# A change to a kernel

A Trainium2 kernel in raw Bass. Each change is traced through the code before it is run; then its result is given, and at the end why.

## The inputs

From the reference program:

~~~python
D_MODEL = 2048
BATCH = 1
SEQ = 512
DEPTH = 1
N_MIXERS = 3
GRID_W = 64
BRANCH_W = D_MODEL
NORM_EPS = 1e-6
POOL_WINDOWS = (2, 4, 8, 16)
N_POOL_GROUPS = 4
POOL_GROUP_DIM = BRANCH_W // N_POOL_GROUPS
GLA_HEADS = 4
GLA_KEY_W = D_MODEL // 2
GLA_VAL_W = BRANCH_W
GLA_DK = GLA_KEY_W // GLA_HEADS
GLA_DV = GLA_VAL_W // GLA_HEADS
GLA_LOWRANK = 16
GLA_TAU = 16.0
GLA_CHUNK = 64
ATTN_HEAD_DIM = 128
ATTN_HEADS = BRANCH_W // ATTN_HEAD_DIM
ATTN_KV_HEADS = 4
ATTN_GROUP = ATTN_HEADS // ATTN_KV_HEADS
ATTN_Q_W = ATTN_HEADS * ATTN_HEAD_DIM
ATTN_KV_W = ATTN_KV_HEADS * ATTN_HEAD_DIM
ATTN_BLOCK = 128
ROPE_AXIS_DIM = ATTN_HEAD_DIM // 2
ROPE_THETA = 10000.0
HEAD_DIM = 64
A_Q_HEADS = 12
A_KV_HEADS = 4
A_GROUP = A_Q_HEADS // A_KV_HEADS
WINDOW = 128
BLOCK = 128
B_HEADS = 12
C_HEADS = 4
C_HEAD_DIM = 128
MEM_TOKENS = 256
N_BRANCHES = 3
A_WIDTH = A_Q_HEADS * HEAD_DIM
A_KV_WIDTH = A_KV_HEADS * HEAD_DIM
B_WIDTH = B_HEADS * HEAD_DIM
C_WIDTH = C_HEADS * C_HEAD_DIM
def setup_inputs(seed=0):
    out = dict(first_inputs(seed))
    for name, value in second_inputs(seed + 1).items():
        if name != "x":
            out[name + "_2"] = value
    return out
def setup_inputs(seed=0):
    import zlib
    import numpy as np
    out = dict(_drawn_inputs(seed))
    spreads = {}
    factors = {'b_mod': 4.053,
     'pool_scale': 2.941,
     'norm_gain_2': 8.0,
     'mem_norm_gain_2': 8.0,
     'q_gain_a_2': 8.0,
     'k_gain_a_2': 8.0,
     'sinks_a_2': 200.0,
     'q_gain_b_2': 8.0,
     'k_gain_b_2': 8.0,
     'q_gain_c_2': 8.0,
     'k_gain_c_2': 8.0}
    for name, (base, spread) in spreads.items():
        noise = np.random.default_rng([zlib.crc32(name.encode()), seed]).standard_normal(out[name].shape)
        drawn = base * np.exp(spread * noise) if base else spread * noise
        out[name] = __import__('jax').numpy.asarray(drawn.astype(out[name].dtype))
    for name, factor in factors.items():
        out[name] = (out[name] * factor).astype(out[name].dtype)
    return out
~~~

## The kernel

This version passes the check below. Parts that the changes do not touch are left out, as marked.

~~~python
from contextlib import ExitStack, contextmanager
import numpy as np
import concourse.bass as bass
from concourse import mybir
F32 = mybir.dt.float32
F32R = mybir.dt.float32r
ACT = mybir.ActivationFunctionType
ALU = mybir.AluOpType
P = 128
D = 2048
T = 512
KT = D // P
NB = T // P
MEM = 256
POOL_WINDOWS = (2, 4, 8, 16)
PAD = POOL_WINDOWS[-1] // 2
ROW = T + 2 * PAD
HEAD = 64
GROUPS = 3
HEADS_A, HEADS_B, HEADS_C = 12, 12, 4
EPS = 1e-6
NEG = -1e30
FAR = -1e36
STAGES = [("mem", 2 * HEADS_C), ("front", KT // 2), ("pool_u", KT // 2), ("group_a", 2), ("gate_a", KT // 2),
          ("group_b", 2), ("gate_b", KT // 2), ("pool_out", KT), ("gates_1", 3), ("forget", 1),
          ("b", 4 * HEADS_B // 2), ("a", 2 * (2 + 2 * GROUPS)), ("c", 2 * HEADS_C),
          ("gated", 4), ("branch", KT - 1), ("out", KT)]
FIRST = {}
_n = 0
for _name, _count in STAGES:
    FIRST[_name] = _n
    _n += _count
PANELS = _n
PAIRS = 3 * (KT - 2) // 2
PRODUCTS = 7 * PAIRS
HALF = T // 2
RING = 2 * HEADS_C + KT // 2
FRONT = KT // 2
# ... lines 39 to 45 stand in the diff
_n = 0
for _name, _count in [("b_mod", 3 * KT), ("pool_scale", KT), ("final_g", KT), ("norm_g", KT), ("mem_g", KT),
                      ("b_forget", 1), ("qg_a", 1), ("kg_a", 1), ("qg_b", 1), ("kg_b", 1), ("qg_c", 1),
                      ("kg_c", 1), ("sinks", HEADS_A)]:
    COLS[_name] = (_n, _n + _count)
    _n += _count
NCOLS = _n
CONST = {}
_n = 0
for _name, _count in [("ident", P), ("ones", P), ("blocks", P), ("causal", P), ("edges", 4 * 2 * PAD),
                      ("slopes", HEADS_A)]:
    CONST[_name] = (_n, _n + _count)
    _n += _count
NCONST = _n
def a_heads():
    return [GROUPS * (2 * c + hh) + g for c in range(2) for g in range(GROUPS) for hh in range(2)]
class Step:
    def __init__(self, register, first):
        self.register, self.first = register, first
@contextmanager
def steps(eng, first, end):
    with eng.Fori(first, end) as register:
        yield Step(register, first)
class At:
    def __init__(self, c, k=0, i=None):
        self.c, self.k, self.i = c, k, i
    def __add__(self, n):
        return At(self.c + n, self.k, self.i)
    def __sub__(self, n):
        return At(self.c - n, self.k, self.i)
    def times(self, m):
        return At(self.c * m, self.k * m, self.i)
    def half(self):
        assert self.k % 2 == 0
        return At(self.c // 2, self.k // 2, self.i)
    def parity(self):
        assert self.k % 2 == 0
        return self.c % 2
    def value(self):
        return self.c if self.i is None else self.i.register * self.k + self.c
    def lowest(self):
        return self.c if self.i is None else self.i.first * self.k + self.c
    def positive(self):
        assert self.i is None or self.lowest() > 0
        return self.lowest() > 0
    def pick(self, size=1):
        return slice(self.c, self.c + size) if self.i is None else bass.ds(self.value(), size)
ONE = 1
def program(nc, stream, wmod, cvec, xT, memT, cols_in, const_in, dist_in, x_store, c_store, mkv_store, sig_store, silu_store, out):
    ctx = ExitStack()
    with ctx:
        def sem(name):
            return ctx.enter_context(nc.semaphore(name))
        KB = 1024
# ... lines 100 to 108 left out
        at_x1, at_x2, at_x3 = region(64 * KB), region(64 * KB), region(32 * KB)
# ... lines 110 to 116 left out
        x1_hi = sb("x1_hi", [P, KT, T], F32R, at_x1)
        x1_lo = sb("x1_lo", [P, KT, T], F32R, at_x1 + 32 * KB)
        x2_hi = sb("x2_hi", [P, KT, T], F32R, at_x2)
        x2_lo = sb("x2_lo", [P, KT, T], F32R, at_x2 + 32 * KB)
        x3 = sb("x3", [P, KT, T], F32, at_x3)
        pw_raw = [sb(f"pw_raw{n}", [P, 8 * P], F32, at_x3 + 4 * KB * n) for n in range(6)]
        w_sum = [sb(f"w_sum{n}", [P, 8 * P], F32, at_x3 + 4 * KB * n) for n in (6, 7)]
# ... lines 124 to 126 left out
            cat[0] += (size + 31) // 32 * 32
            assert cat[0] <= at_scratch
            return sb(name, shape, dt, at)
        ident = keep("ident", [P, P], F32, 512)
        ones = keep("ones", [P, P], F32, 512)
        blocks = keep("blocks", [P, P], F32, 512)
        edges = keep("edges", [P, 4, 2 * PAD], F32, 256)
        slopes = keep("slopes", [P, HEADS_A], F32, 48)
        causal = keep("causal", [P, P], F32, 512)
        cols = keep("cols", [P, NCOLS], F32, 4 * NCOLS)
        mod = keep("mod", [P, 3 * KT], F32, 4 * 3 * KT)
        hn_g = keep("hn_g", [P, KT], F32, 4 * KT)
        g_sq = keep("g_sq", [P, KT], F32, 4 * KT)
        mod_part = keep("mod_part", [P, 4], F32, 16)
        neg_max = keep("neg_max", [P, 8], F32, 32)
        den = keep("den", [P, 8], F32, 32)
        rden = keep("rden", [P, 8], F32, 32)
        sink_exp = keep("sink_exp", [P, 8], F32, 32)
        sink_col = keep("sink_col", [P, 2], F32, 8)
        neg_sink = keep("neg_sink", [P, 2], F32, 8)
        arrived = keep("arrived", [P, 8], F32, 32)
        def col(name, n=None):
            a, b = COLS[name]
            if n is None:
                return cols[:, a:b]
            return cols[:, (n + a).pick()] if isinstance(n, At) else cols[:, a + n:a + n + 1]
        tmp = sb("tmp", [P, 2, T], F32, at_scratch)
        var = sb("var", [P, T], F32, at_scratch + 4 * KB)
        rs = sb("rs", [P, T], F32, at_scratch + 6 * KB)
        rs_sq = sb("rs_sq", [P, T], F32, at_scratch + 8 * KB)
        urow = sb("urow", [P, ROW], F32, at_scratch + 4 * KB)
        wsum = [sb(f"wsum{n}", [P, ROW], F32, at_scratch + 4 * KB + (n + 1) * 4 * ROW) for n in range(2)]
        at_upper = at_scratch + 4 * KB + 3 * 4 * ROW
        r_x = sb("r_x", [P, T], F32, at_upper)
        sig0 = sb("sig0", [P, T], F32, at_upper)
        turn = [sb("turn0", [P, T], F32, at_scratch + 2 * KB), sb("turn1", [P, T], F32, at_upper)]
        c_rows = sb("c_rows", [P, D], F32, at_upper + 2 * KB)
        sq_a = sb("sq_a", [P, T], F32, at_upper)
        sq_b = sb("sq_b", [P, T], F32, at_scratch + 4 * KB)
        sum_a = sb("sum_a", [P, T], F32, at_scratch + 6 * KB)
        sum_b = sb("sum_b", [P, T], F32, at_scratch + 8 * KB)
        r_one = sb("r_one", [P, T], F32, at_upper + 8 * KB)
        r_both = sb("r_both", [P, T], F32, at_upper + 6 * KB)
        x_in = sb("x_in", [P, 2, T], F32, at_scratch)
        gate_sig = sb("gate_sig", [P, 3, T], F32, at_upper)
        sig_back = [gate_sig, sb("sig_back1", [P, 3, T], F32, at_scratch)]
        part = [sb("part0", [P, T], F32, at_upper + 6 * KB), sb("part1", [P, T], F32, at_scratch + 8 * KB)]
        later_terms = sb("later_terms", [P, HALF], F32, at_scratch)
        pair_sum = sb("pair_sum", [P, T], F32, at_upper)
        logits = [sb(f"logits{n}", [P, T], F32, at_upper + 2 * KB * (n + 1)) for n in range(2)]
# ... lines 177 to 183 stand in the diff
        memn_hi = sb("memn_hi", [P, KT, MEM], F32R, at_x1 + 16 * KB)
        x_squares = sb("x_squares", [P, 4, 2 * T], F32, at_x1 + 32 * KB)
        mem_raw = sb("mem_raw", [P, KT, MEM], F32, at_x1 + 48 * KB)
        memn_lo = sb("memn_lo", [P, KT, MEM], F32R, at_x1 + 48 * KB)
        mem_plain = sb("mem_plain", [P, 2, MEM], F32, at_w)
        mem_out = sb("mem_out", [P, 2, MEM], F32, at_w + 2 * KB)
        msrc0 = sb("msrc0", [P, MEM], F32, at_w + 4 * KB)
        r_mem = sb("r_mem", [P, MEM], F32, at_scratch + 3 * KB)
        q_t = sb("q_t", [P, T], F32, at_x2)
        k_t = sb("k_t", [P, T], F32, at_x2 + 2 * KB)
        v_n = sb("v_n", [P, NB, P], F32, at_x2 + 4 * KB)
        z_exp = sb("z_exp", [P, T], F32, at_x2 + 6 * KB)
        z_t = sb("z_t", [P, T], F32, at_x2 + 8 * KB)
        msrc = sb("msrc", [P, T], F32, at_x2 + 10 * KB)
        probs = sb("probs", [P, 2, 10 * P], F32, at_x2 + 12 * KB)
        probs_t = sb("probs_t", [P, 2, 10 * P], F32, at_x2 + 22 * KB)
        neg_c = sb("neg_c", [P, 2, T], F32, at_x2 + 32 * KB)
        bias_a = sb("bias_a", [P, 2, 2 * P], F32, at_x2 + 36 * KB)
        dist_a = sb("dist_a", [P, 2 * P], F32, at_x2 + 38 * KB)
        zero_c = sb("zero_c", [P, MEM], F32, at_x2 + 39 * KB)
        plain = sb("plain", [P, T], F32, at_x2 + 46 * KB)
        square_hi = sb("square_hi", [P, T], F32R, at_x2 + 48 * KB)
        square_lo = sb("square_lo", [P, T], F32R, at_x2 + 50 * KB)
        blocks_r = sb("blocks_r", [P, P], F32R, at_x2 + 52 * KB)
        ones_r = sb("ones_r", [P, P], F32R, at_x2 + 52 * KB + 512)
        f_a = sb("f_a", [P, T], F32, at_x2 + 40 * KB)
        f_b = sb("f_b", [P, T], F32, at_x2 + 42 * KB)
        f_c = sb("f_c", [P, T], F32, at_x2 + 44 * KB)
        bank = [ctx.enter_context(nc.psum_tensor(f"bank{n}", [P, T], F32)) for n in range(8)]
        acc = bank[0:2]
        score = bank[2:4]
        attend = bank[2:6]
        ctx_out = bank[6]
        misc = bank[7]
        terms, row_1, third, row_2 = bank[2], bank[3], bank[4], bank[5:8]
        consts_loaded, cols_loaded = sem("consts_loaded"), sem("cols_loaded")
        mem_loaded = [sem(f"mem_part{n}_loaded") for n in range(4)]
        c_loaded, dist_loaded = sem("c_loaded"), sem("dist_loaded")
        x_loaded = [sem(f"x_part{n}_loaded") for n in range(4)]
        front_loaded = [sem(f"front_raw{n}_loaded") for n in range(4)]
        c_ready, c_spread = sem("c_silu_ready"), sem("c_silu_spread")
# ... lines 225 to 231 stand in the diff
        xr_ready, scale_ready, shift_ready = sem("xr_ready"), sem("scale_ready"), sem("shift_ready")
        mem_square_ready, mem_sum_full = sem("mem_square_ready"), sem("mem_sum_full")
        memn_hi_ready, memn_ready = sem("memn_high_ready"), sem("memn_ready")
        mem_plain_ready = sem("mem_plain_ready")
        hs_hi, hs_ready = sem("hs_high_ready"), sem("hs_ready")
        turn_made, h_hi, h_ready = sem("turn_made"), sem("h_high_ready"), sem("h_ready")
        hn_hi = sem("hn_high_ready")
        yz_hi, y_hi = sem("yz_high_ready"), sem("y_high_ready")
        acc_free = [sem(f"acc{n}_free") for n in range(2)]
        msrc_ready, misc_full, misc_free = sem("msrc_ready"), sem("misc_full"), sem("misc_free")
        mem_k_ready, mem_v_ready, mem_out_stored = sem("mem_k_ready"), sem("mem_v_ready"), [sem(f"mem_out{n}_stored") for n in range(2)]
        urow_zeroed, urow_ready, urow_used = sem("urow_zeroed"), sem("urow_ready"), sem("urow_used")
        sig_ready, sig_used = sem("sig_ready"), sem("sig_used")
        pooled_made, pooled_hi, pooled_ready = sem("pooled_made"), sem("pooled_high_ready"), sem("pooled_ready")
        group_ready = sem("group_result_ready")
        yg_made, yg_hi, yg_ready = sem("yg_made"), sem("yg_high_ready"), sem("yg_ready")
        x_in_loaded = [sem(f"x_in{n}_loaded") for n in range(2)]
        x1_ready, sq_ready, sq_added = sem("x1_ready"), sem("square_ready"), sem("square_added")
        sums_full = sem("sums_full")
        hn_ready = sem("hn_ready")
        x1_stored = [sem(f"x1_pair{n}_stored") for n in range(KT // 2)]
        b11_made, t_made, t_hi, t_ready = sem("b11_made"), sem("t_sums_made"), sem("t_high_ready"), sem("t_split")
        pw_loaded = [sem(f"pw_raw{n}_loaded") for n in range(6)]
        w_sum_made, pw_hi_ready, pw_lo_ready = sem("w_sum_made"), sem("pw_hi_ready"), sem("pw_lo_ready")
        product_done, term_copied = sem("product_done"), sem("first_term_copied")
        second_made, third_made, fourth_made = sem("second_sum_made"), sem("third_sum_made"), sem("fourth_sum_made")
        row_read, logits_made, sig_made = sem("row_read"), sem("logits_made"), sem("sigmoid_made")
        sig_stored = [sem(f"sigmoid{n}_stored") for n in range(2)]
        sig_loaded = [sem(f"sigmoids{n}_loaded") for n in range(2)]
        f_abs, f_ln, c_neg_ready, c_stored = sem("f_abs_ready"), sem("f_ln_ready"), sem("c_neg_ready"), sem("c_stored")
        neg_c_loaded = [sem(f"neg_c{n}_loaded") for n in range(2)]
        k_loaded, v_loaded = sem("k_loaded"), sem("v_loaded")
        q_ready, k_ready, v_ready = sem("q_ready"), sem("k_ready"), sem("v_ready")
        plain_ready, square_hi_ready = sem("plain_ready"), sem("square_hi_ready")
        sums_of_ones_ready = sem("blocks_and_ones_rounded")
        z_made, z_exp_ready = sem("z_made"), sem("z_exp_ready")
        f_raw_ready = sem("f_raw_ready")
        score_full, score_read = sem("score_full"), sem("score_read")
        exp_done, sink_done = sem("exp_done"), sem("sink_exp_done")
        probs_ready, turned_full, turned_copied = sem("probs_ready"), sem("turned_full"), sem("turned_copied")
        pv_done, ctx_free = sem("pv_done"), sem("ctx_free")
        yz_ready, gate_made, gsig_ready = sem("yz_split"), sem("gate_made"), sem("gate_sig_ready")
        y_ready, y_split = sem("y_ready"), sem("y_split")
        x_back_loaded = [sem(f"x_back{n}_loaded") for n in range(2)]
        result_ready, result_stored = sem("result_ready"), [sem(f"result{n}_stored") for n in range(2)]
        from_one = [*acc_free, ctx_free, misc_free, misc_full, pv_done, *result_stored,
                       score_read, sig_used, turned_copied]
        TOTAL = 4 * PANELS
        def load_panel(sp, g):
            srcs = [stream[g.pick(), :, half * 8 * P:(half + 1) * 8 * P].rearrange("a p n -> p (a n)") for half in range(2)]
# ... lines 282 to 289 left out
        def split_hi(act, t):
# ... lines 291 to 300 left out
            if (s - 3).positive():
                act.wait_ge(w_used, (s - 3).value())
# ... lines 303 to 317 left out
        def panel(pe, g, r, x_hi, x_lo, between=None, tokens=T, ready=None):
            pe.wait_ge(acc_free[r.parity()], (r.half() + ONE).value())
            for q in range(4):
# ... lines 321 to 329 left out
                mm.then_inc(w_used, 1)
# ... lines 331 to 484 left out
        def act_window(act, w):
            at = w.attention
            for s in range(8):
# ... lines 488 to 492 left out
                if s == 0 and w.prev == "f":
                    act.wait_ge(w_used, t.value())
# ... lines 495 to 516 left out
        def dve_gate(dve, r, t, b):
            dve.wait_ge(w_used, t.value())
# ... lines 519 to 571 left out
        def dve_window(dve, w):
            at = w.attention
            before = acc[(w.r - 1).parity()]
            for s in range(8):
# ... lines 576 to 584 left out
                if s == 0 and w.prev == "v":
                    dve.wait_ge(w_used, t.value())
# ... lines 587 to 589 left out
                if s == 0 and w.prev == "z":
                    dve.wait_ge(w_used, t.value())
# ... lines 592 to 609 left out
                if s == 4 and w.first != "gate":
                    dve.wait_ge(w_used, t.value())
# ... lines 612 to 731 left out
        def _(sp):
# ... lines 733 to 739 left out
            def mod_rows(m):
                k = (KT + m if m < KT else m - KT if m < 2 * KT else m) * P
                if MOD_BEFORE[m] is not None:
                    sp.wait_ge(wmod_used, MOD_BEFORE[m] + 1)
                sp.dma_start(wmod_sb[MOD_SLOT[m]][:, :], wmod[k:k + P, :]).then_inc(wmod_loaded[MOD_SLOT[m]], 16)
# ... lines 745 to 779 left out
            for g in range(RING + 7, FIRST["pool_out"] + 1):
                load_panel(sp, At(g))
            for m in range(KT):
                load_panel(sp, At(FIRST["pool_out"] + 1 + m))
# ... lines 784 to 790 left out
            def load_factor(l, i=None):
# ... lines 792 to 794 left out
                elif a == 0:
                    sp.wait_ge(w_sum_made, ((pair - 2).times(4) + 4).value())
                elif a == 1:
                    sp.wait_ge(pw_lo_ready, ((pair - 2).times(7) + 7).value())
                elif a == 2:
# ... lines 800 to 845 left out
        def _(pe):
# ... lines 847 to 874 left out
            for j in range(4):
                pe.wait_ge(hs_ready, 4 * (j + 1))
                for o in range(FRONT):
# ... lines 878 to 887 left out
                    mm.then_inc(w_used, 1)
            for i in range(KT // 2):
                panel(pe, At(FIRST["pool_u"] + i), At(RESULT["pool_u"] + i), x1_hi, x1_lo)
            def group(grp, g, r):
                pe.wait_ge(pooled_ready, 4 * grp + 4)
                for q in range(4):
# ... lines 894 to 898 left out
                    mm.then_inc(w_used, 1)
            for grp in range(2):
                group(grp, FIRST["group_a"] + grp, RESULT["group_a"] + 4 * grp)
            for j in range(4):
                pe.wait_ge(h_ready, 4 * (j + 1))
                for o in range(FRONT):
# ... lines 905 to 910 left out
                    mm.then_inc(w_used, 1)
# ... lines 912 to 915 left out
            g, r = FIRST["pool_out"], RESULT["pool_out"]
# ... lines 917 to 967 left out
            def branches(g, r, ready=None):
                tiles = HEADS_A * HEAD // P, HEADS_B * HEAD // P, HEADS_C
                ends = [sum(tiles[:n + 1]) for n in range(3)]
                for q in range(4):
# ... lines 972 to 981 left out
                    mm.then_inc(w_used, 1)
# ... lines 983 to 997 left out
        def _(act):
# ... lines 999 to 1062 left out
            def u_out(n):
                if n < FRONT:
                    act.wait_ge(hs_ready, KT)
                    act.wait_ge(w_used, 4 * FIRST["front"] + 3 * FRONT + n + 1)
                    source = bank[n]
                else:
                    act.wait_ge(w_used, 4 * (FIRST["pool_u"] + n - FRONT + 1))
# ... lines 1070 to 1096 left out
            def group_out(n):
                g, r = (FIRST["group_a"], RESULT["group_a"]) if n < 8 else (FIRST["group_b"] - 2, RESULT["group_b"] - 8)
                act.wait_ge(w_used, 4 * g + n + 1)
                nc.scalar.activation(x3[:, n, :], acc[(r + n) % 2][:, :], ACT.Copy, scale=col("pool_scale", n)).then_inc(group_ready, 1)
                act.drain().then_inc(acc_free[(r + n) % 2], 1)
            def gate_sigmoid(n):
                act.wait_ge(w_used, 4 * FIRST["gate_a"] + 3 * FRONT + n + 1 if n < FRONT else 4 * (FIRST["gate_b"] + n - FRONT + 1))
# ... lines 1104 to 1176 left out
            def token_sums_hi(k):
                if k == 0:
                    act.wait_ge(w_used, 4 * FIRST["gates_1"])
# ... lines 1180 to 1209 left out
            for m in range(KT):
                for s in range(4):
                    split_hi(act, At(4 * (FIRST["pool_out"] + m) + s))
# ... lines 1213 to 1224 left out
            for s in range(12):
# ... lines 1226 to 1244 left out
                if s == 10:
                    act.wait_ge(w_used, 4 * FIRST["forget"] - 2)
# ... lines 1247 to 1249 left out
            act.wait_ge(w_used, 4 * FIRST["forget"])
# ... lines 1251 to 1318 left out
        def _(dve):
# ... lines 1320 to 1329 left out
            def mod_column(m):
                slot = MOD_SLOT[m]
                dve.wait_ge(wmod_loaded[slot], 16 * (MOD_NTH[m] + 1))
                nc.vector.memset(arrived[:, slot % 8:slot % 8 + 1], 0.0)
                nc.vector.tensor_tensor_reduce(out=wmod_sb[slot][:, :], in0=wmod_sb[slot][:, :], in1=c_rows[:, :], scale=1.0,
                                               scalar=0.0, op0=ALU.mult, op1=ALU.add,
                                               accum_out=mod_part[:, m % 4:m % 4 + 1]).then_inc(wmod_used, 1)
            def mod_biases(m, count, plus):
                dve.drain()
                at = [KT, 0, 2 * KT][m // KT] + m % KT
                a, b = COLS["b_mod"]
                return nc.vector.scalar_tensor_tensor(mod[:, at:at + count], mod_part[:, m % 4:m % 4 + count], plus,
                                                      cols[:, a + at:a + at + count], ALU.add, ALU.add)
# ... lines 1343 to 1364 left out
            def mem_result(n):
                dve.wait_ge(w_used, 4 * n)
# ... lines 1367 to 1392 left out
            for n in range(2 * HEADS_C):
                for s in range(4):
# ... lines 1395 to 1410 left out
                    if 1 <= n <= 4 and s == 1:
                        mod_column(n - 1)
                    if n == 4 and s == 1:
                        mod_biases(0, 4, 1.0).then_inc(scale_ready, 1)
# ... lines 1415 to 1428 left out
            for j in range(4):
                for o in range(FRONT):
                    split_lo(dve, At(4 * FIRST["front"] + FRONT * j + o))
                    if j < 3 and o < 4:
                        scale_rows(4 * (j + 1) + o)
                        mod_column(4 * (j + 1) + o)
                    if j < 3 and o == 3:
                        mod_biases(4 * (j + 1), 4, 1.0).then_inc(scale_ready, 1)
# ... lines 1437 to 1439 left out
                    if j == 3 and o in (1, 3, 5, 7):
                        mod_column(KT + o // 2)
            mod_biases(KT, 4, 0.0).then_inc(shift_ready, 1)
# ... lines 1443 to 1474 left out
            def turned(k):
                dve.wait_ge(w_used, 4 * (FIRST["group_a"] - 1) + k // 4 + 1)
# ... lines 1477 to 1489 left out
                    dve.drain().then_inc(acc_free[n % 2], 1)
                dve.wait_ge(group_ready, n + 1)
                nc.vector.tensor_tensor(tmp[:, 1, :], tmp[:, 1, :], x3[:, n, :], ALU.mult).then_inc(yg_made, 1)
            def yg_low(n):
                dve.wait_ge(yg_hi, n + 1)
                nc.vector.tensor_tensor(x2_lo[:, n, :], tmp[:, 1, :], x2_hi[:, n, :].bitcast(F32),
                                        ALU.subtract).then_inc(yg_ready, 1)
            for i in range(KT // 2):
                for s in range(4):
                    split_lo(dve, At(4 * (FIRST["pool_u"] + i) + s))
                    if s in (0, 2) and i < 6:
                        mod_column(KT + 4 + 2 * i + s // 2)
                        if s == 2 and i % 2 == 1:
                            mod_biases(KT + 2 + 2 * i, 4, 0.0).then_inc(shift_ready, 1)
                    if s == 1:
                        window_sums(i)
                        window_mean(i)
                    if s == 3:
                        pooled_low(i)
                    if i == KT // 2 - 1 and s == 3:
                        turned(0)
                        turned(1)
            for i in range(2):
                for s in range(4):
                    split_lo(dve, At(4 * (FIRST["group_a"] + i) + s))
                    h_low(4 * i + s)
                    dve.drain()
                    turned(2 + 4 * i + s)
            for i in range(KT // 2):
                for s in range(4):
                    split_lo(dve, At(4 * (FIRST["gate_a"] + i) + s))
                    if i < 2:
                        h_low(8 + 4 * i + s)
                    if 4 * i + s < 6:
                        dve.drain()
                        turned(10 + 4 * i + s)
                    if s == 1:
                        window_sums(8 + i)
                        window_mean(8 + i)
                    if i == 6 and s in (2, 3):
                        yg_low(s - 2)
                    if i == 6 and s in (1, 2):
                        gated(s - 1)
                    if s == 3:
                        pooled_low(8 + i)
            for i in range(2):
                for s in range(4):
                    split_lo(dve, At(4 * (FIRST["group_b"] + i) + s))
                    n = 2 + 4 * i + s
                    if 2 < n <= FRONT:
# ... lines 1540 to 1552 stand in the diff
                        yg_low(7 + i)
            def residual(m):
                r = RESULT["pool_out"] + m
                dve.wait_ge(w_used, 4 * (FIRST["pool_out"] + m + 1))
                dve.wait_ge(x_in_loaded[m % 2], 16 * (m // 2 + 1))
                nc.vector.scalar_tensor_tensor(x3[:, m, :], acc[r % 2][:, :], mod[:, 2 * KT + m:2 * KT + m + 1],
                                               x_in[:, m % 2, :], ALU.mult, ALU.add).then_inc(x1_ready, 1)
                dve.drain().then_inc(acc_free[r % 2], 1)
            def normed_low(m):
                dve.wait_ge(hn_hi, m + 1)
                nc.vector.scalar_tensor_tensor(x1_lo[:, m, :], x3[:, m, :], hn_g[:, m:m + 1],
                                               x1_hi[:, m, :].bitcast(F32), ALU.mult, ALU.subtract).then_inc(hn_ready, 1)
            def sums(m):
                square = (sq_a, sq_b)[m % 2]
                dve.drain()
                dve.wait_ge(sq_ready, m + 1)
                if m == 0:
                    nc.vector.tensor_copy(sum_a[:, :], square[:, :])
                    nc.vector.tensor_scalar(sum_b[:, :], square[:, :], g_sq[:, :1], None, ALU.mult).then_inc(sq_added, 1)
                else:
                    nc.vector.tensor_tensor(sum_a[:, :], sum_a[:, :], square[:, :], ALU.add)
                    nc.vector.scalar_tensor_tensor(sum_b[:, :], square[:, :], g_sq[:, m:m + 1], sum_b[:, :],
                                                   ALU.mult, ALU.add).then_inc(sq_added, 1)
            def token_sums(k, half):
                one, two = x3[:, 2 * k, :], x3[:, 2 * k + 1, :]
                g_one, g_two = hn_g[:, 2 * k:2 * k + 1], hn_g[:, 2 * k + 1:2 * k + 2]
                dve.drain()
                if half == 0:
                    dve.wait_ge(b11_made, k + 1)
                    dve.wait_ge(x1_stored[k], 32)
                    nc.vector.scalar_tensor_tensor(one[:, HALF:], one[:, HALF:], g_one, one[:, :HALF], ALU.mult, ALU.subtract)
                    dve.drain()
                    nc.vector.scalar_tensor_tensor(two[:, HALF:], two[:, HALF:], g_two, one[:, HALF:], ALU.mult, ALU.subtract)
                else:
                    nc.vector.scalar_tensor_tensor(two[:, :HALF], two[:, :HALF], g_two, two[:, HALF:], ALU.mult, ALU.subtract)
                    nc.vector.tensor_tensor(one[:, :HALF], two[:, HALF:], one[:, :HALF], ALU.subtract)
                    dve.drain().then_inc(t_made, 1)
            def two_tiles(x, k):
                return x[:, 2 * k:2 * k + 2, :].rearrange("p a t -> p (a t)")
            def token_sums_lo(k):
                dve.wait_ge(t_hi, k + 1)
                nc.vector.tensor_tensor(two_tiles(x2_lo, k), two_tiles(x3, k), two_tiles(x2_hi, k).bitcast(F32),
                                        ALU.subtract).then_inc(t_ready, 1)
            def factor_lo(f):
                if not f.exists():
                    return
                dve.drain()
                source = raw_of(f, {0: 0, 1: 1, 6: 3}[f.o])[0] if f.o in (0, 1, 6) else w_sum[f.o % 2]
                dve.wait_ge(pw_hi_ready, (f.n + 1).value())
                nc.vector.tensor_tensor(pw_lo[f.slot][:, :], source[:, :], pw_hi[f.slot][:, :].bitcast(F32),
# ... lines 1603 to 1615 left out
            def first_row(pair):
                dve.drain()
                dve.wait_ge(product_done, (pair.times(7) + 5).value())
                dve.wait_ge(sig_stored[0], (pair + 2).times(16).value())
                nc.vector.tensor_tensor(logits[0][:, :], pair_sum[:, :], row_1[:, :], ALU.add).then_inc(row_read, 1)
                logits_of(0)
            def second_row(pair, j):
                dve.drain()
                dve.wait_ge(product_done, (pair + 1).times(7).value())
                dve.wait_ge(sig_stored[1], (pair + 1).times(16).value())
                term = later_terms[:, :].unsqueeze(1).broadcast_to([P, 2, HALF])
                nc.vector.tensor_tensor(logits[1][:, :].rearrange("p (a t) -> p a t", a=2), term,
                                        row_2[j][:, :].rearrange("p (a t) -> p a t", a=2), ALU.add).then_inc(row_read, 1)
                logits_of(1)
            def plain_gate(b):
                r = RESULT["gates_1"] + b
                dve.wait_ge(w_used, 4 * (FIRST["gates_1"] + b + 1))
                if b == 2:
                    dve.wait_ge(sig_stored[0], 16)
                nc.vector.tensor_tensor(logits[b % 2][:, :], acc[r % 2][:, :], r_both[:, :], ALU.mult).then_inc(logits_made, 1)
                dve.drain().then_inc(acc_free[r % 2], 1)
            def dve_product(l, i=None):
                f = Factor(l, i)
                if f.o == 6 and Factor(l + 1, i).exists():
                    weight_sum(Factor(l + 3, i))
                if f.o in (0, 1, 2):
                    weight_sum(Factor(l + 3, i))
                if f.o == 3 and f.pair.positive():
                    second_row(f.pair - 1, (f.j - 1) % 3)
                if f.o == 3 and not f.pair.positive():
                    plain_gate(2)
                if f.o == 4:
                    dve.wait_ge(product_done, (f.pair.times(7) + 4).value())
                    dve.wait_ge(term_copied, (f.pair + 1).value())
                    nc.vector.tensor_tensor(later_terms[:, :], pair_sum[:, :HALF], terms[:, HALF:], ALU.add).then_inc(second_made, 1)
                    dve.drain()
                    nc.vector.tensor_tensor(pair_sum[:, HALF:], later_terms[:, :], row_2[f.j][:, HALF:], ALU.add).then_inc(fourth_made, 1)
                if f.o == 5:
                    first_row(f.pair)
                if f.o == 6:
                    dve.drain()
                    dve.wait_ge(product_done, (f.pair.times(7) + 6).value())
                    nc.vector.tensor_tensor(later_terms[:, :], later_terms[:, :], third[:, :HALF], ALU.add).then_inc(third_made, 1)
                factor_lo(Factor(l + 2, i))
            for m in range(KT):
                for s in range(4):
                    split_lo(dve, At(4 * (FIRST["pool_out"] + m) + s))
                    if m >= 3 and m % 2 == 1 and s in (1, 2):
                        token_sums((m - 3) // 2, s - 1)
                    if m == 0 and s == 0:
# ... lines 1666 to 1671 stand in the diff
                        normed_low(m - 1)
                    if m > 0 and s == 3:
                        sums(m - 1)
            g = FIRST["gates_1"]
            for s in range(12):
                if s < 9:
                    split_lo(dve, At(4 * g + s))
                if s == 0:
                    residual(KT - 1)
                if s == 1:
                    normed_low(KT - 1)
                    sums(KT - 1)
                if s in (2, 3):
                    token_sums_lo(s - 2)
                if s == 3:
                    dve.wait_ge(sums_full, 2)
                    variance(score[0][:, :], T, D)
                    rstd_newton(dve, r_one[:, :], T, At(6))
                    nc.vector.scalar_tensor_tensor(var[:, :], score[1][:, :], 1.0 / D, r_one[:, :], ALU.mult, ALU.mult)
                    dve.drain().then_inc(score_read, 1)
                    nc.vector.tensor_tensor(var[:, :], var[:, :], r_one[:, :], ALU.mult)
                    dve.drain()
                    nc.vector.tensor_scalar(var[:, :], var[:, :], EPS, None, ALU.add).then_inc(var_ready, 1)
                if s == 4:
                    token_sums(KT // 2 - 1, 0)
                    token_sums(KT // 2 - 1, 1)
                    norms_end(dve)
                if s == 5:
                    plain_gate(0)
                    token_sums_lo(2)
                if 6 <= s < 10:
                    token_sums_lo(s - 3)
                if s == 10:
                    token_sums_lo(KT // 2 - 1)
                    plain_gate(1)
                    factor_lo(Factor(0))
                if s == 11:
                    weight_sum(Factor(2))
                    factor_lo(Factor(1))
            for l in range(21):
                dve_product(l)
            with steps(dve, 1, PAIRS // 3 - 1) as i:
                for l in range(21):
                    dve_product(l, i)
            for l in range(PRODUCTS - 21, PRODUCTS):
                dve_product(l)
            for t in range(3):
                split_lo(dve, At(4 * FIRST["forget"] - 3 + t))
            for s in range(4):
                split_lo(dve, At(4 * FIRST["forget"] + s))
# ... lines 1722 to 1731 left out
            def branch(n, b, slot, loaded):
# ... lines 1733 to 1739 left out
                dve.wait_ge(w_used, (t + (b + 2)).value())
# ... lines 1741 to 1771 left out
                    if s == 3:
                        low_part(n - 1, x1_hi, x1_lo, y_hi, y_split)
            branch_beat(At(1), 1, At(1), (0, None))
            with steps(dve, 0, KT // 2 - 1) as i:
                branch_beat(At(2, 2, i), 0, At(1, 1, i), (1, At(1, 1, i)))
                branch_beat(At(3, 2, i), 1, At(2, 1, i), (0, At(1, 1, i)))
            branch(At(KT - 1), 2, 1, At(KT // 2))
            dve.drain()
            low_part(At(KT - 1), x1_hi, x1_lo, y_hi, y_split)
            def finish(n):
                rr = n + RESULT["out"]
                back = x_back[:, n.parity(), :]
                dve.wait_ge(x_back_loaded[n.parity()], ((n.half() + 1).times(16)).value())
                nc.vector.scalar_tensor_tensor(back, back, col("final_g", n), r_one[:, :], ALU.mult, ALU.mult)
                dve.drain()
                dve.wait_ge(w_used, (n + FIRST["out"] + 1).times(4).value())
                dve.wait_ge(result_stored[n.parity()], (n.half().times(16) + ONE).value())
                nc.vector.tensor_tensor(result[:, n.parity(), :], acc[rr.parity()][:, :], back,
                                        ALU.add).then_inc(result_ready, 1)
                dve.drain().then_inc(acc_free[rr.parity()], 1)
            def out_beat(n, peeled=False):
                for s in range(4):
                    split_lo(dve, (n + FIRST["out"]).times(4) + s)
                    if s == 0 and not peeled:
                        finish(n - 1)
            out_beat(At(0), peeled=True)
            out_beat(At(1))
            with steps(dve, 1, KT // 2 - 1) as i:
                for slot in range(2):
                    out_beat(At(slot, 2, i))
            out_beat(At(KT - 2))
            out_beat(At(KT - 1))
            finish(At(KT - 1))
        @block.gpsimd
        def _(pool):
            for name, dst in (("ident", ident), ("blocks", blocks), ("slopes", slopes)):
                a, b = CONST[name]
                pool.dma_start(dst[:, :], const_in[:, a:b]).then_inc(consts_loaded, 16)
            a, b = CONST["edges"]
            pool.dma_start(edges[:, :, :].rearrange("p a b -> p (a b)"), const_in[:, a:b]).then_inc(consts_loaded, 16)
            a, b = CONST["causal"]
            pool.dma_start(causal[:, :], const_in[:, a:b]).then_inc(consts_loaded, 16)
            pool.wait_ge(c_ready, 1)
            pool.dma_start(silu_store, c_rows[:1, :]).then_inc(c_spread, 16)
            pool.wait_ge(c_spread, 16)
            pool.dma_start(c_rows[:, :], silu_store.to_broadcast([P, D])).then_inc(c_copied, 16)
            for i in range(2 * HEADS_C):
                if i < HEADS_C:
                    pool.wait_ge(mem_k_ready, i + 1)
                else:
# ... lines 1822 to 1833 stand in the diff
                pool.wait_ge(sig_made, (m + 1).value())
                pool.dma_start(sig_store[n.pick(), b, :, :].rearrange("a p t -> p (a t)"),
                               logits[slot][:, :]).then_inc(sig_stored[slot], 16)
            for b in range(3):
                sigmoid_store(At(b), At(1), b, b % 2)
            with steps(pool, 0, PAIRS // 3) as i:
                for b in range(3):
                    for e in range(2):
                        sigmoid_store(At(3 + 2 * b + e, 6, i), At(2 + e, 2, i), b, e)
            pool.wait_ge(c_neg_ready, 1)
            pool.dma_start(c_store, f_a[:HEADS_B, :]).then_inc(c_stored, 16)
            pool.wait_ge(c_stored, 16)
            forget_rows(pool, At(0))
            windows(pool, pool_window)
def panels(w):
    k, n = w.shape
    return w.reshape(k // P, P, n // P, P).transpose(2, 1, 0, 3).reshape(n // P, P, k)
def weight_stream(inputs):
    w_in = inputs["w_in_2"][0]
    sizes = [HEADS_A * HEAD, HEADS_A * HEAD // GROUPS, HEADS_A * HEAD // GROUPS, HEADS_A * HEAD] + \
        [HEADS_B * HEAD] * 4 + [HEADS_B, HEADS_C * P, HEADS_C * P, 3 * D]
    qa, ka, va, za, qb, kb, vb, zb, fb, qc, zc, gates = np.split(w_in, np.cumsum(sizes)[:-1], axis=1)
    order = np.concatenate([np.arange(HEAD * h, HEAD * h + HEAD) for h in a_heads()])
    qa, za = panels(qa[:, order]), panels(za[:, order])
    ka, va = panels(ka), panels(va)
    qb, kb, vb, zb, qc, zc = (panels(w) for w in (qb, kb, vb, zb, qc, zc))
    mem = panels(inputs["w_mem_kv_2"][0])
    pool_in = panels(inputs["pool_w_in"][0])
    grouped = []
    for w in inputs["pool_w_grp"][0]:
        grouped.append(panels(w).transpose(1, 0, 2).reshape(1, P, 4 * w.shape[0]))
    forget = np.zeros((D, P), np.float32)
    forget[:, :HEADS_B] = fb
    gates = [panels(g) for g in np.split(gates, 3, axis=1)]
    branch = panels(np.concatenate([inputs["w_branch_a_2"][0][order], inputs["w_branch_b_2"][0],
                                    inputs["w_branch_c_2"][0]]))
    pool_out, w_out = panels(inputs["pool_w_out"][0]), panels(inputs["w_out_2"][0])
    even_odd = [*range(0, KT, 2), *range(1, KT, 2)]
    pairs = [g[n:n + 2].reshape(2, P, KT, P)[:, :, even_odd].reshape(2, P, D) for n in range(2, KT, 2) for g in gates]
    def mixed(*parts):
        return np.stack(parts, axis=1).reshape(-1, P, D)
    a = []
    for c in range(2):
        a += [ka[c:c + 1], va[c:c + 1]]
        for g in range(GROUPS):
            j = GROUPS * c + g
            a += [qa[j:j + 1], za[j:j + 1]]
    u, g = pool_in[:KT], pool_in[KT:]
    def by_rows(eight):
        return eight.reshape(2, 4, P, 4, 4 * P).transpose(3, 0, 2, 1, 4).reshape(FRONT, P, D)
    return np.ascontiguousarray(np.concatenate(
        [mem, by_rows(u[:FRONT]), u[FRONT:], *grouped[:2], by_rows(g[:FRONT]), *grouped[2:], g[KT // 2:], pool_out, *(g[1:2] for g in gates), panels(forget),
# ... lines 1886 to 1937 left out
~~~

## The check

Each version is built for the chip and then run in the instruction-level simulator with its race detector on. The run must end, and the outputs must be finite and agree with the reference within bounds. A version can fail by a data race, a semaphore race, a deadlock, NaN or inf, wrong values, a read of memory that it has not written, or a refusal by the build. The simulator fills memory that was never written with NaN and refuses most reads of bytes that still belong to an earlier tile.

## Change 1, to the kernel above

~~~diff
--- before.py
+++ after.py
@@ -39,7 +39,7 @@
 RESULT = {"mem": 0, "front": 8, "pool_u": 10, "group_a": 18, "gate_a": 26, "group_b": 28, "gate_b": 36,
           "pool_out": 44, "gates_1": 60, "forget": 63, "b": 64, "a": 88, "c": 104, "gated": 112, "branch": 118,
           "out": 118 + 3 * (KT - 1)}
-MOD_SLOT = [m % 4 for m in range(KT + 4)] + [2 + m % 4 for m in range(KT - 4)] + [6 + m % 2 for m in range(KT)]
+MOD_SLOT = [m % 4 for m in range(KT + 4)] + [2 + m % 4 for m in range(KT - 4)] + [6 + m % 2 for m in range(KT - 4)] + [8 + m % 2 for m in range(4)]
 MOD_NTH = [MOD_SLOT[:m].count(MOD_SLOT[m]) for m in range(3 * KT)]
 MOD_BEFORE = [max((k for k in range(m) if MOD_SLOT[k] == MOD_SLOT[m]), default=None) for m in range(3 * KT)]
 COLS = {}
@@ -177,7 +177,7 @@
         x_back = sb("x_back", [P, 2, T], F32, at_upper)
         result = sb("result", [P, 2, T], F32, at_upper + 4 * KB)
         at_mod = [at_x2, at_x2 + 8 * KB, at_x2 + 16 * KB, at_x2 + 24 * KB, at_x2 + 48 * KB, at_x2 + 56 * KB,
-                  at_x3, at_x3 + 8 * KB]
+                  at_x3, at_x3 + 8 * KB, at_x1 + 24 * KB, at_x1 + 56 * KB]
         wmod_sb = [sb(f"wmod{n}", [P, D], F32, at) for n, at in enumerate(at_mod)]
         front_raw = sb("front_raw", [P, 4, D], F32, at_x2 + 32 * KB)
         mem_squares = sb("mem_squares", [P, 4, 4 * MEM], F32, at_x1)
@@ -225,7 +225,7 @@
         ones_loaded, c_copied = sem("ones_loaded"), sem("c_rows_copied")
         w_loaded = [sem(f"w_half{n}_loaded") for n in range(2)]
         hi_ready, lo_ready, w_used = sem("w_hi_ready"), sem("w_lo_ready"), sem("w_quarter_used")
-        wmod_loaded, wmod_used = [sem(f"wmod{n}_loaded") for n in range(8)], sem("wmod_used")
+        wmod_loaded, wmod_used = [sem(f"wmod{n}_loaded") for n in range(10)], sem("wmod_used")
         x_square_ready, x_square_added = sem("x_square_ready"), sem("x_square_added")
         x_pair_summed = sem("x_pair_summed")
         var_ready, rs_ready = sem("var_ready"), sem("rs_ready")
@@ -1540,13 +1540,14 @@
                         yg_low(n - 1)
                     if n < FRONT:
                         gated(n)
+            def gate_column(n):
+                mod_column(2 * KT + n)
+                mod_biases(2 * KT + n, 1, 0.0)
             for i in range(KT // 2):
                 for s in range(4):
                     split_lo(dve, At(4 * (FIRST["gate_b"] + i) + s))
-                    if s in (1, 3):
-                        mod_column(2 * KT + 2 * i + s // 2)
-                    if s == 3:
-                        mod_biases(2 * KT + 2 * i, 2, 0.0)
+                    if s in ((1, 3), (2,))[i % 2]:
+                        gate_column(3 * (i // 2) + {1: 0, 3: 1, 2: 2}[s])
                     if i > 0 and s == 0:
                         gated(7 + i)
                     if i > 0 and s == 2:
@@ -1666,6 +1667,8 @@
                         gated(KT - 1)
                     if m == 0 and s == 2:
                         yg_low(KT - 1)
+                    if m in (4, 6, 8, 10) and s == 1:
+                        gate_column(KT - 4 + (m - 4) // 2)
                     if m > 0 and s == 0:
                         residual(m - 1)
                     if m > 0 and s == 2:
@@ -1822,12 +1825,18 @@
                     pool.wait_ge(mem_v_ready, i + 1 - HEADS_C)
                 pool.dma_start(mkv_store[i, :, :], mem_out[:, i % 2, :]).then_inc(mem_out_stored[i % 2], 16)
             pool.wait_ge(yg_made, 8)
-            for n in range(KT):
+            def gate_rows(n):
                 m = 2 * KT + n
-                if n >= 2:
+                if n == KT - 4:
+                    pool.wait_ge(w_used, 4 * FIRST["pool_out"])
+                elif n >= 2 and n != KT - 3:
                     pool.wait_ge(wmod_used, m - 1)
                 pool.dma_start(wmod_sb[MOD_SLOT[m]][:, :], wmod[m * P:(m + 1) * P, :]).then_inc(wmod_loaded[MOD_SLOT[m]], 16)
+            for n in range(KT - 4):
+                gate_rows(n)
             for k in range(KT):
+                if k in (0, 2, 4, 6):
+                    gate_rows(KT - 4 + k // 2)
                 pool.wait_ge(x1_ready, k + 1)
                 pool.dma_start(x_store[k, :, :], x3[:, k, :]).then_inc(x1_stored[k // 2], 16)
             def sigmoid_store(m, n, b, slot):
~~~

### Trace

1. Hunks in order.
   - `MOD_SLOT`: columns m=32..43 keep slots 6 and 7. Columns m=44..47 move to slots 8 and 9.
   - `at_mod`: adds `at_x1 + 24 KB` and `at_x1 + 56 KB`, one 8 KB tile each.
   - `wmod_loaded`: 8 semaphores become 10.
   - gate_b loop on the Vector queue: columns are taken three per two panels through `gate_column`, with one-wide biases.
   - pool_out loop: `gate_column` at m=4, 6, 8, 10 with s=1.
   - Pool queue: `gate_rows`. Twelve loads come before the x_store loop and four inside it, and the wait for n=12 is now on `w_used`.

2. Slot tables. The list length is 20+12+12+4 = 48 = 3*KT. For n = m-32, n=12 and 14 use slot 8, while n=13 and 15 use slot 9. `MOD_NTH` gives 0 for 44 and 45, and 1 for 46 and 47. `dve.wait_ge(wmod_loaded[slot], 16 * (MOD_NTH[m] + 1))` therefore waits for 16, 16, 32, 32 on fresh semaphores. `arrived[:, slot % 8 ...]` gives columns 0 and 1, inside width 8. Entries below 32 are unchanged, so the SP queue's `mod_rows` see the same slots and `MOD_BEFORE`. The visible declarations come to roughly 155 semaphores, and the Trainium skill's overview gives 256 per core, of which some are reserved, so two more likely fit.

3. gate_b loop. Even i takes s=1 and s=3, giving columns 3*(i//2)+0 and +1. Odd i takes s=2, giving +2. So i=0 gives 0,1; i=1 gives 2; i=4 gives 6,7; i=7 gives 11. Twelve columns run in ascending order. In pool_out, `KT - 4 + (m - 4) // 2` gives 12, 13, 14, 15. `wmod_used` therefore still reaches m+1 after column m.

4. Biases. `mod_biases(2 * KT + n, 1, 0.0)` takes `at = 32 + n` and part column `m % 4`, the same column that `accum_out` of column m wrote. `dve.drain()` stands between the reduce and that read, which covers the same-engine read of a fresh statistic. Each mod entry is written once. Residual(11) needs `mod[43]`, made in gate_b i=7. Residual(12), in trip m=13, needs `mod[44]`, made in trip 4. Residual(15), in the gates_1 part, needs `mod[47]`, made in trip 10. Each residual ends in a drain, so several drains stand between each writer and its reader.

5. Pool waits for n=2..11. `pool.wait_ge(wmod_used, m - 1)` means column m-2 is finished, and that is the previous user of the same slot: m=34 waits for 33 (column 32), m=43 waits for 42 (column 41). The first two loads follow `yg_made` 8, the last read of x3 tiles 0..7 by `gated`. Slots 6 and 7 cover x3's first 16 KB, exactly those tiles. Residual(0) writes x3 tile 0 in pool_out trip 1, after column 11 on the same queue. No overlap in time remains.

6. Is x1 free when n=12 and n=13 are loaded? x1_hi is 16 tiles of 2 KB, so +24 KB is x1_hi tiles 12..15 and +56 KB is x1_lo tiles 12..15. The load waits for `4 * FIRST["pool_out"]`. Every earlier panel adds four: `panel` and `group` one per quarter, and the front loops 4*FRONT for FRONT panels. At that value every matmul up to gate_b's end is complete. The Trainium skill's TensorE page has matmuls start and complete in program order, so an increment on the last one covers the earlier reads. Element writers of x1 before that point feed those matmuls through their ready semaphores.

7. Does pool_out itself read x1? Its PE lines are left out. The gated result goes to `x2_hi` and `x2_lo`, the low part in `yg_low`, and `normed_low(m - 1)` overwrites x1_lo tiles while the pool_out panels are still running. So the moving operand of pool_out is x2. n=13 has no wait of its own, but it follows n=12's wait on the same issuing queue, so its issue is also after `w_used`.

8. Reuse of slots 8 and 9. n=14 has m=46 and waits for `wmod_used` 45, which is column 44, slot 8. n=15 waits for 46, which is column 45, slot 9. The second increment of `wmod_loaded[8]` can only come after the Vector wait for the first, so no increment mixes.

9. Next writer of those bytes. `normed_low(12)` writes x1_lo tile 12 in trip 13, later on the queue than column 47 in trip 10. On the Scalar side, x1_hi tile 12 is made from x3 tile 12, which residual(12) produces with `x1_ready` 13 in trip 13; the Scalar lines with its wait are left out. Residual(12) comes after drains that follow the last in-place reduce, so a wait for the tile it consumes covers this write. Every x1 tile is fully rewritten before the gates_1 stage uses it.

10. Is `c_rows` still whole in pool_out? It lies at at_upper+2 KB to +10 KB. With ROW = 512+16 = 528, at_upper is scratch + 4096 + 6336 = scratch + 10432. In this phase `sq_a` uses at_upper to +2 KB, `sq_b` scratch+4..6 KB, `sum_a` +6..8 KB, and `sum_b` +8..10 KB, ending at 10240, below 10432. `x_in` takes scratch+0..4 KB. `r_one` at +8 KB is printed as written by `rstd_newton` in gates_1 s=3, after column 15. `r_both` and `logits` are used from the gates_1 stage on. `gate_sig`, `part`, `x_back` and `result` come later still. The operand is intact for trips 4 to 10 as far as the printed lines show.

11. Can the queues block each other? At k=0 Pool waits for all gate_b panels. The Vector queue passes gate_b with only columns 0..11, all loaded before that wait. Column 12 is needed in trip 4, and its load is issued before the wait for `x1_ready` 1. Column 13 is issued at k=2 after `x1_ready` 2 (trip 2) and needed in trip 6. n=14 is issued at k=4: it waits for column 44 (trip 4 s=1), after `x1_ready` 4 (trip 4 s=0), and is needed in trip 8. n=15 at k=6 waits for column 45, made in trip 6, and is needed in trip 10.

12. Stores behind those waits. `token_sums(0)` in trip 3 needs tiles 0 and 1 stored, and k=0,1 need only `w_used` and `x1_ready` 2. Trip 5 needs tiles 2 and 3, and n=13 at k=2 does not block. Trip 7 needs tiles 4 and 5, behind n=14's wait on trip 4. Trip 9 needs tiles 6 and 7, behind n=15's wait on trip 6. Every wait points backwards, so no cycle forms.

13. Neighbours of the added instructions. The pool_out columns sit after `split_lo` at s=1 of even m, while `token_sums` runs only at odd m. They write the wmod tile, `arrived`, `mod_part` and one column of `mod`, none of which `split_lo`, `residual` or `sums` uses in that trip. The Vector operands are SBUF fp32 over all partitions, the same form as before, now at other addresses.

14. Weighing. The riskiest new access is the DMA of n=12 and n=13 over x1 tiles 12..15. It is closed by `pool.wait_ge(w_used, 4 * FIRST["pool_out"])` before it and by column 47 preceding residual(12) after it. The remaining doubt is left-out Scalar code that might touch those tiles or `c_rows`' bytes during pool_out. The forecast is that the check is met.

Verdict before the run: it passes the check (chance of passing: 86 in 100).

### Result

The version passed the check. It also gave the right result on a Trainium2 chip.

## Why change 1 passed

A near version deadlocked:

~~~text
DeadlockException: Deadlock detected!
simulate(): machine quiescent with 31 timeline(s) still parked — deadlock:
  core 0 I-13065: parked on SemWait { wait: SyncWait { sync_type: semaphore, id: 122, ant_name: Some("w_hi_ready"), wait_mode: sem_ge_imm, wait_value: Some(193), wait_reg: None }, receive_overhead_ns: 7 }
  core 0 I-16122: parked on SemWait { wait: SyncWait { sync_type: semaphore, id: 135, ant_name: Some("wmod_used"), wait_mode: sem_ge_imm, wait_value: Some(45), wait_reg: None }, receive_overhead_ns: 8 }
[cut]
~~~

From that version to this one:

~~~diff
--- before.py
+++ after.py
@@ -1826,12 +1826,16 @@
                 pool.dma_start(mkv_store[i, :, :], mem_out[:, i % 2, :]).then_inc(mem_out_stored[i % 2], 16)
             pool.wait_ge(yg_made, 8)
-            for n in range(KT):
+            def gate_rows(n):
                 m = 2 * KT + n
                 if n == KT - 4:
                     pool.wait_ge(w_used, 4 * FIRST["pool_out"])
-                if n >= 2 and n not in (KT - 4, KT - 3):
+                elif n >= 2 and n != KT - 3:
                     pool.wait_ge(wmod_used, m - 1)
                 pool.dma_start(wmod_sb[MOD_SLOT[m]][:, :], wmod[m * P:(m + 1) * P, :]).then_inc(wmod_loaded[MOD_SLOT[m]], 16)
+            for n in range(KT - 4):
+                gate_rows(n)
             for k in range(KT):
+                if k in (0, 2, 4, 6):
+                    gate_rows(KT - 4 + k // 2)
                 pool.wait_ge(x1_ready, k + 1)
                 pool.dma_start(x_store[k, :, :], x3[:, k, :]).then_inc(x1_stored[k // 2], 16)
~~~

The easiest place to break is the shared Pool queue, which carries both the late weight loads and the x1 stores. `gate_rows` for n=14 waits for `wmod_used` 45, which only column 44 gives, in trip 4 of the pool_out loop. One trip earlier the Vector queue runs `token_sums(0, ...)`, whose `dve.wait_ge(x1_stored[k], 32)` needs tiles 0 and 1 stored from Pool. The line `if k in (0, 2, 4, 6):` puts n=14 after stores 0 to 3, so trip 3 passes and column 44 follows.

The near version placed the whole loop `for n in range(KT):` before any store. Its message shows a wait for `wmod_used` 45 still parked, which matches n=14 (m-1 = 45). Stores 0 and 1 were then never issued, so Scalar's `first_block(0)` likely stood at `x1_stored[0]` in trip 3; that line is in the cut part. The parked `w_hi_ready` 193 is 4*48+1, the first quarter of pool_out trip 4, which Vector's `split_lo` waits for in trip 3 at s=1, ahead of `token_sums(0, 0)`: Scalar gives it only after `first_block(0)`, so it is a link of the cycle. Its `if` in place of `elif` changes nothing. The rule comes from the code: a queue cannot reach a store behind a wait whose increment needs that store.

The trace in hindsight. Steps 11 and 12 decided it: they traced n=14's wait to trip 4 and the stores of tiles 0 and 1 to trip 3, the cycle that the near version has. Recounted: 154 printed semaphores against "roughly 155", `4 * FIRST["pool_out"]` = 176, and at_upper at scratch + 10432. Steps 7, 9 and 10 rested partly on left-out PE and Scalar lines. The pass, with the correct result on the chip, settles those doubts about x1 and `c_rows` for this run.

To carry over. When loads that wait on a consumer's progress share an issuing queue with stores which that consumer waits for, compare the trip that gives each load's awaited value with the trip that needs each store queued behind it.
